# A change to a kernel

A Trainium2 kernel in raw Bass. Each change is traced through the code before it is run; then its result is given, and at the end why.

## The inputs

From the reference program:

~~~python
D_MODEL = 1024
BATCH = 1
SEQ = 512
DEPTH = 1
GRID_W = 64
CTX_LEN = 256
RMS_EPS = 1e-6
D_MIX = 2 * D_MODEL
HEAD_DIM = 64
SSD_WIDTH = D_MIX // 2
SSD_HEADS = SSD_WIDTH // HEAD_DIM
SSD_GROUPS = 4
SSD_HPG = SSD_HEADS // SSD_GROUPS
SSD_STATE = 128
SSD_CONV = 5
SSD_CHUNK = 128
SSD_CONV_DIM = SSD_WIDTH + 2 * SSD_GROUPS * SSD_STATE
HY_WIDTH = D_MIX - SSD_WIDTH
HY_HEADS = HY_WIDTH // HEAD_DIM
HY_ORDER = 2
HY_SHORT = 3
HY_EMB = 33
HY_BANDS = (HY_EMB - 1) // 2
HY_HIDDEN = 64
HY_TARGET = 1e-2
HY_FAST_DECAY = 0.3
HY_SLOW_DECAY = 1.5
HY_MAX_DECAY = math.log(HY_TARGET) / HY_FAST_DECAY
HY_MIN_DECAY = math.log(HY_TARGET) / HY_SLOW_DECAY
PEER_HEADS = 8
PEER_KEYS = 128
PEER_EXPERTS = PEER_KEYS * PEER_KEYS
PEER_TOPK = 16
PEER_DKEY = 256
PEER_BLOCK = 128
OFF_XBC = SSD_WIDTH
OFF_DT = OFF_XBC + SSD_CONV_DIM
OFF_HY = OFF_DT + 2 * SSD_HEADS
D_IN_PROJ = OFF_HY + (HY_ORDER + 1) * HY_WIDTH
DEPTH_2 = 2
ROPE_THETA = 10000.0
Q_BLOCK = 128
MLA_HEADS = 8
def setup_inputs(seed=0):
    out = dict(first_inputs(seed))
    for name, value in second_inputs(seed + 1).items():
        if name != "x":
            out[name + "_2"] = value
    return out
def setup_inputs(seed=0):
    import zlib
    import numpy as np
    out = dict(_drawn_inputs(seed))
    spreads = {}
    factors = {'ctx': 3.095,
     'norm1': 2.821,
     'ssd_conv_b': 3.69,
     'ssd_d': 8.0,
     'ssd_norm': 4.584,
     'hy_b1': 3.011,
     'hy_norm': 4.807,
     'final_norm': 2.749,
     'ctx_2': 3.59,
     'b_mod_2': 8.0,
     'ln1_g_2': 11.782,
     'ln1_b_2': 12.63,
     'ln2_g_2': 11.363,
     'ln2_b_2': 13.233,
     'ffn_conv_b_2': 38.386,
     'mla_q_norm_2': 8.0,
     'mla_w_qb_2': 7.876,
     'mla_kv_norm_2': 8.0,
     'mla_w_kvb_2': 2.805,
     'swa_sink_2': 64.0,
     'diff_lam_q1_2': 2.905,
     'diff_lam_k1_2': 5.572,
     'diff_lam_q2_2': 8.0,
     'diff_lam_k2_2': 8.0,
     'diff_subln_g_2': 64.0}
    for name, (base, spread) in spreads.items():
        noise = np.random.default_rng([zlib.crc32(name.encode()), seed]).standard_normal(out[name].shape)
        drawn = base * np.exp(spread * noise) if base else spread * noise
        out[name] = jnp.asarray(drawn.astype(out[name].dtype))
    for name, factor in factors.items():
        out[name] = (out[name] * factor).astype(out[name].dtype)
    return out
~~~

## The kernel

This version passes the check below. Parts that the changes do not touch are left out, as marked.

~~~python
import math
from contextlib import ExitStack
import numpy as np
import concourse.bass as bass
from concourse import mybir
F = mybir.dt.float32
FR = mybir.dt.float32r
U32 = mybir.dt.uint32
ALU = mybir.AluOpType
AF = mybir.ActivationFunctionType
AX = mybir.AxisListType.X
EPS = 1e-6
# ... lines 13 to 25 left out
SEG2, SEG1 = [(0, 512), (512, 768)], [(0, 512)]
# ... lines 27 to 30 left out
def bc(ap, axis, shape):
    return ap.unsqueeze(axis).to_broadcast(shape)
# ... lines 33 to 35 left out
    def up(self, *name):
        self.n += 1
        if name:
            self.name(*name)
        return self.sem, 1
# ... lines 41 to 43 left out
    def at(self, *name):
        return self.sem, 1 if self.table is None else self.table[name]
    def now(self):
        return self.sem, self.n
# ... lines 48 to 50 left out
    def up(self):
        self.n += 16
        return self.sem, 16
    def at(self, nth=1):
        return self.sem, 16 * nth
# ... lines 56 to 58 left out
    def wait_ge(self, *counts):
        for c in counts:
            if c is None:
                continue
            if isinstance(c, list):
                self.wait_ge(*c)
                continue
            sem, n = c
            if n > self.had.get(id(sem), 0):
                self.had[id(sem)] = n
                self.e.wait_ge(sem, n)
class Blank:
    def then_inc(self, sem, n):
        return self
# ... lines 73 to 79 left out
        self.nc, self.size, self.offset, self.at, self.names = nc, size, offset, 0, {}
    def take(self, name, n, dtype=F):
        self.at += -self.at % 8
        a, self.at = self.at, self.at + n
        assert self.at <= self.size, (name, self.at, self.size)
        key = f"{name}_{a}_{n}"
        if key not in self.names:
            self.names[key] = self.nc.alloc_sbuf_tensor_at(key, [128, n], dtype, offset=self.offset + 4 * a)
        return self.names[key][:, :]
# ... lines 89 to 92 left out
        self.ap, self.table, self.use, self.user, self.prev, self.ends, self.at = ap, table, {}, [None] * 8, {}, {}, {}
    def take(self, name, n=1, among=(0, 1, 2, 3, 4, 5, 6, 7)):
        i = self.at.get(among, 0)
        i += -i % n
        if i + n > len(among):
            i = 0
        self.at[among] = (i + n) % len(among)
        ids = among[i:i + n]
        assert ids[-1] - ids[0] == n - 1 and name not in self.use, name
        self.use[name] = ids
        self.prev[name] = [self.user[b] for b in ids]
        for b in ids:
            self.user[b] = name
        return self.of(name)
# ... lines 107 to 115 left out
class Ring:
# ... lines 117 to 124 left out
    def at(self, name):
        i = self.place[name]
        return self.sems[i % self.n], 16 * (i // self.n + 1)
# ... lines 128 to 130 left out
    def load(self, sp, last=None):
        while self.next < len(self.order) and (last is None or self.next <= self.place[last]):
            name, src, w, parts = self.order[self.next]
            if self.next >= self.n and self.table is not None:
                sp.wait_ge(*self.table[self.order[self.next - self.n][0]])
            sp.e.dma_start(self.of(name), src).then_inc(self.sems[self.next % self.n], 16)
            self.next += 1
# ... lines 138 to 192 left out
def project(k, pe, name, x, segs, M=128, each=None):
# ... lines 194 to 204 left out
def project_abreast(k, pe, names, x, segs, each, among=(0, 1, 2, 3, 4, 5, 6, 7)):
# ... lines 206 to 228 left out
def tensor_columns(k, pe, key, sources, n, w, among=(0, 1, 2, 3, 4, 5, 6, 7)):
# ... lines 230 to 236 left out
def tensor_along(k, pe, key, segs, among=(0, 1, 2, 3, 4, 5, 6, 7)):
# ... lines 238 to 264 left out
    m.at = k.base
# ... lines 266 to 278 left out
    m.at = sprev
# ... lines 280 to 283 left out
    m.at = k.rest
    k.f3 = v3(m.take("xin", 4096), 512)
    m.at = k.base
    k.c3 = v3(m.take("cin", 2048), 256)
    m.at = at_xl
    k.sqt, k.rstd1 = [m.take("sq1", 768) for _ in range(2)], m.take("rstd1", 768)
    m.at = at_BT
    k.mrow = m.take("mrow", 2048)
    k.wdt = [m.rounded("wdt", 256) for _ in range(2)]
    m.at = at_small
# ... lines 294 to 304 left out
    e, P, V, A, B, R = pe.e, k.P, k.V, k.A, k.B, k.R
# ... lines 306 to 369 left out
def vector_inproj(k, dv):
    e, P, V, A, B, R = dv.e, k.P, k.V, k.A, k.B, k.R
# ... lines 372 to 454 left out
    for j in range(16):
        raw, acc = k.raws[j % 2], k.accs[j % 2]
# ... lines 457 to 480 left out
def scalar_inproj(k, ac):
    e, P, V, A, B, R, W = ac.e, k.P, k.V, k.A, k.B, k.R, k.W
# ... lines 483 to 515 left out
    for j in range(16):
        raw, acc, si = k.raws[j % 2], k.accs[j % 2], k.sil[j % 3]
# ... lines 518 to 565 left out
    m.at = k.rest
# ... lines 567 to 571 left out
    m.at = k.rest + 6656
# ... lines 573 to 575 left out
    m.at = k.rest + 7424
# ... lines 577 to 580 left out
    for at in (5120, 7424):
        m.at = k.rest + at
# ... lines 583 to 586 left out
def tensor_ssd(k, pe):
    e, P, V, A, G, B, S = pe.e, k.P, k.V, k.A, k.G, k.B, k.sq
# ... lines 589 to 598 left out
    def both(c):
# ... lines 600 to 655 left out
    e, P, V, A, G, B, S = dv.e, k.P, k.V, k.A, k.G, k.B, k.sq
# ... lines 657 to 743 left out
    e, P, V, A, B = ac.e, k.P, k.V, k.A, k.B
# ... lines 745 to 755 left out
    e, P, V, A, G, S = po.e, k.P, k.V, k.A, k.G, k.sq
# ... lines 757 to 780 left out
def tensor_means(k, pe, key, n, sq, place, rows, among=(0, 1, 2, 3, 4, 5, 6, 7)):
# ... lines 782 to 796 left out
def tensor_back(k, pe, key, g, w, out, among=(0, 1, 2, 3, 4, 5, 6, 7)):
# ... lines 798 to 802 left out
    m.at = k.base + 12288
    k.v, k.x1, k.x2 = (v3(m.take(n, 4096), 512) for n in ("hv", "hx1", "hx2"))
    k.dft1, k.dft2, k.dft3 = m.take("dft1", 2304), m.take("dft2", 2048), m.take("dft3", 2048)
    at = m.at
    m.at = k.base + 24576
    k.zsq, k.zr = [m.take("zsq", 512) for _ in range(8)], m.take("zr", 512)
    m.at = at
# ... lines 810 to 816 left out
    m.at = top
# ... lines 818 to 822 left out
    m.at = k.base + 4096
# ... lines 824 to 831 left out
    e, P, V, A, G, B, R = pe.e, k.P, k.V, k.A, k.G, k.B, k.R
# ... lines 833 to 913 left out
def vector_hyena(k, dv):
    e, P, V, A, G, B, R = dv.e, k.P, k.V, k.A, k.G, k.B, k.R
# ... lines 916 to 932 left out
    for j in range(24):
        raw, acc = k.hraw[j % 2], k.hacc[j % 2]
# ... lines 935 to 1035 left out
    e, P, V, A, G, B, W = ac.e, k.P, k.V, k.A, k.G, k.B, k.W
# ... lines 1037 to 1073 left out
def pool_hyena(k, po):
    e, P, V, A, G, B, W = po.e, k.P, k.V, k.A, k.G, k.B, k.W
# ... lines 1076 to 1098 left out
    for n in range(4):
# ... lines 1100 to 1103 left out
        if n < 3:
# ... lines 1105 to 1111 stand in the diff
    dv.e.tensor_tensor_reduce(junk, w, crow[1], 1.0, 0.0, ALU.mult, ALU.add, mod[:, j, 1:2]).then_inc(*V.up())
# ... lines 1113 to 1118 stand in the diff
    k.crow0b = k.dft1[:, 0:1024]
    k.crow2a, k.junk2a = [k.dft1[:, 1024:2048], k.dft2[:, 0:1024]], k.dft2[:, 1024:2048]
def out_half(k, pe, j, i2):
    e, P, V, B, R = pe.e, k.P, k.V, k.B, k.R
# ... lines 1123 to 1151 left out
def vector_out(k, dv):
    e, P, V, A, B, R = dv.e, k.P, k.V, k.A, k.B, k.R
    m = k.mod1
    def step(j):
        w = R.of(("wmod", j))
# ... lines 1157 to 1163 stand in the diff
    step(24)
    step(25)
    vector_inverse(k, dv, "hyn", 16, k.KK[:, 0:512])
    for n in range(8):
        dv.wait_ge(P.at("hyn", "back", n))
# ... lines 1169 to 1178 stand in the diff
            step(i)
        for i in MODS_OUT[j]:
            modulated(k, dv, i, k.crow2a, k.junk2a)
        if j == 7:
            dv.wait_ge(V.now())
            e.tensor_tensor(m[:, 24:40, 0], m[:, 24:40, 0], k.vec["bmod"][:, 24:40], ALU.add).then_inc(*V.up())
            dv.wait_ge(V.now())
            e.scalar_tensor_tensor(out=k.pg2, in0=m[:, 32:40, 0], scalar=1.0, in1=k.vec["norm2"], op0=ALU.add, op1=ALU.mult).then_inc(*V.up())
# ... lines 1187 to 1191 left out
def scalar_out(k, ac):
    A, V, x2 = k.A, k.V, k.x2
    ac.wait_ge(k.crow[0].at(2))
    ac.e.activation(k.crow0b, k.crow0b, AF.Silu).then_inc(*A.up("crow0b"))
    for i in range(2):
        ac.wait_ge(k.crow[1 + i].at())
        ac.e.activation(k.crow2a[i], k.crow2a[i], AF.Silu).then_inc(*A.up("crow2a", i))
# ... lines 1199 to 1206 left out
def pool_out(k, po):
    po.wait_ge(k.P.at("K", 3, 3, 1))
    po.e.dma_start(k.crow0b, k.d["crow"][0]).then_inc(*k.crow[0].up())
    po.wait_ge(k.V.at("hout", 3), k.P.at("inv", 3, 3))
# ... lines 1211 to 1216 stand in the diff
    for j in range(1, 6):
# ... lines 1218 to 1230 left out
def lay_peer(k):
    m = k.mem
    m.at = k.base
    k.pfh, k.pfl = [m.rounded("pfh", 512) for _ in range(8)], [m.rounded("pfl", 512) for _ in range(8)]
    m.at = low = k.base + 12288
# ... lines 1236 to 1238 left out
    m.at = low
# ... lines 1240 to 1252 left out
    m.at = at1 + 5120
    k.EG.append(m.take("EG", 512))
    m.at = at1
    k.o1 = [m.take("o1", 512) for _ in range(NO)]
    k.o2 = [m.take("o2", 512) for _ in range(NO)]
    m.at = at2
    k.gl0 = [m.take("gl0", DENSE) for _ in range(6)]
    assert m.at <= at2 + 3072
    m.at = at2 + 3072
    k.stage = [m.take("stage", 4096) for _ in range(2)]
    m.at = k.base + 8192
# ... lines 1264 to 1270 left out
    m.at = 53184 - 6 * 1024 - 2048 * 7
# ... lines 1272 to 1292 stand in the diff
    e, P, V, A, G, B = pe.e, k.P, k.V, k.A, k.G, k.B
# ... lines 1294 to 1296 left out
    def scores(n):
        bank = B.take(("sc", n))
        pe.wait_ge(A.at("qs", n), k.ktl.at(), B.free(("sc", n)))
# ... lines 1300 to 1351 left out
def deal():
    cost, load, out = {"pool": 0.84, "scalar": 0.87, "vector": 0.29}, {"pool": 0.0, "scalar": 0.0, "vector": 0.0}, []
# ... lines 1354 to 1366 left out
    at = 128 + 4 * u % 128
    return k.sq["iota"].unsqueeze(1).to_broadcast([128, 4, 128]), bc(k.B.of(("eg", u // 32))[:, at:at + 4], 2, [128, 4, 128])
def top16(k, dv, groups):
    e, V = dv.e, k.V
# ... lines 1371 to 1383 left out
# ... lines 1384 to 1389 stand in the diff
    for j in range(10):
# ... lines 1391 to 1395 left out
        if j > 1 and j - 2 not in SECONDS:
            dv.wait_ge(A.at("n2", "hi", j - 2))
            e.scalar_tensor_tensor(out=k.pfl[j - 2], in0=k.pft[j - 2], scalar=m[:, 22 + j, 0:1], in1=k.pfh[j - 2].bitcast(F), op0=ALU.add,
# ... lines 1399 to 1409 left out
    def choose(tt):
# ... lines 1411 to 1413 left out
        for lo, hi, w, at in ((0, 4, 16, 0), (4, 16, 4, 64)):
            for hd in range(8):
                o = c3[:, hd, at:at + w * (hi - lo)].rearrange("p (i j) -> p i j", j=w)
                shape = [128, hi - lo, w]
                e.tensor_tensor(o, bc(v4_[:, hd, 0, lo:hi], 2, shape), bc(v4_[:, hd, 1, 0:w], 1, shape), ALU.add).then_inc(*V.up())
# ... lines 1419 to 1507 left out
    for u in range(SPREADS):
# ... lines 1509 to 1512 left out
        dv.wait_ge(P.at("sp", u - NO) if u >= NO else None)
# ... lines 1514 to 1527 left out
# ... lines 1528 to 1533 stand in the diff
        x = k.pft[j]
        ac.wait_ge(V.at("n2", "x", j))
        e.activation(k.pfh[j], x, AF.Identity, bias=k.mod1[:, 24 + j, 0:1]).then_inc(*A.up("n2", "hi", j))
        if j in SECONDS:
            ac.wait_ge(A.now())
            e.activation(x, x, AF.Identity, bias=k.mod1[:, 24 + j, 0:1]).then_inc(*A.up("n2", "g", j))
# ... lines 1540 to 1554 left out
    def gelu(n):
        ac.wait_ge(P.at(("U", n), 0), k.hkeep.at() if n > 5 else None)
# ... lines 1557 to 1606 left out
def pool_route(k, po):
    e, P, V, G, W, S = po.e, k.P, k.V, k.G, k.W, k.sq
# ... lines 1609 to 1613 left out
    e.dma_start(k.kt, k.d["subkeys"]).then_inc(*k.ktl.up())
    e.dma_start(k.d["hkeep"], k.h).then_inc(*k.hkeep.up())
    for n in range(1, 16):
        W.lo(po, ("wq", n))
    po.wait_ge(k.hkeep.at())
# ... lines 1619 to 1627 left out
    for u in range(SPREADS):
# ... lines 1629 to 1631 left out
        for i in range(4):
            q = 4 * u + i
            if OWN[q] == "pool":
                po.wait_ge(V.at("EG", u // 32), P.at("sp", u - NO) if u >= NO else None)
                e.tensor_scalar(k.o1[n][:, 128 * i:128 * i + 128], S["iota"], k.EG[0][:, q:q + 1], k.EG[2][:, q:q + 1], ALU.is_equal,
# ... lines 1637 to 1643 stand in the diff
    if n >= AHEAD:
# ... lines 1645 to 1654 left out
    e, P, V, A, G, B, W = pe.e, k.P, k.V, k.A, k.G, k.B, k.W
# ... lines 1656 to 1672 left out
    for gi in range(NG):
# ... lines 1674 to 1689 left out
def vector_experts(k, dv):
    e, P, V, A, B = dv.e, k.P, k.V, k.A, k.B
# ... lines 1692 to 1694 left out
    def up(n):
        b = n // 4
        G4 = k.Gb[b % 2].rearrange("p (c e t) -> p c e t", c=CHUNKS, e=4)
        x, y = gelus(k, n), products(k, n)
        dv.wait_ge(A.at("gelu", n), k.Gl[b % 2].at(b // 2 + 1))
        e.tensor_tensor(v3(y, 32), v3(x, 32), G4[:, :, n % 4, :], ALU.mult).then_inc(*V.up("act", n))
        dv.wait_ge(A.at("Ah", n), P.at("used", ("V", n - 4)) if n > 3 else None)
        e.tensor_tensor(k.Al[n % 4], y, k.Ah[n % 4].bitcast(F), ALU.subtract).then_inc(*V.up("A", n))
        if n >= AHEAD:
            B.over((("U", n), 0), V.now())
    def row(s):
# ... lines 1706 to 1708 left out
        dv.wait_ge(k.rowl[s % 4].at(s // 4 + 1))
# ... lines 1710 to 1729 left out
    for gi in range(NG):
        rows = chosen_rows(gi)
# ... lines 1732 to 1739 stand in the diff
                row(s)
        for n in (2 * gi, 2 * gi + 1):
# ... lines 1742 to 1748 stand in the diff
        if i % 3:
# ... lines 1750 to 1753 left out
    dv.wait_ge(k.hkeep.at(2))
# ... lines 1755 to 1762 left out
def scalar_experts(k, ac):
    e, P, V, A, B, W = ac.e, k.P, k.V, k.A, k.B, k.W
    everyone(k, ac, "route")
    def up(n):
        W.hi(ac, ("U", n))
        ac.wait_ge(P.at(("U", n), 0))
        e.activation(gelus(k, n), B.of((("U", n), 0))[:, 0:DENSE], AF.Gelu).then_inc(*A.up("gelu", n))
        if n < AHEAD:
            B.over((("U", n), 0), A.now())
# ... lines 1772 to 1776 left out
    ac.wait_ge(k.stl[0].at(6), k.stl[1].at(5))
    rounded(0)
    rounded(1)
    for gi in range(NG):
        for n in (2 * gi + 2, 2 * gi + 3):
            if AHEAD <= n < 128:
                ac.wait_ge(V.at("act", EARLY - 1))
# ... lines 1784 to 1792 stand in the diff
# ... lines 1793 to 1808 left out
def pool_experts(k, po):
    e, G, W, V = po.e, k.G, k.W, k.V
    everyone(k, po, "route")
    po.wait_ge(k.stl[0].at(6), k.stl[1].at(5))
    def row(s):
# ... lines 1814 to 1817 left out
        at = bass.IndirectOffsetOnAxis(ap=which, axis=0)
# ... lines 1819 to 1826 stand in the diff
# ... lines 1827 to 1831 left out
    e.dma_start(k.X[:, :, 0:512], k.d["hkeep"]).then_inc(*k.hkeep.up())
    e.dma_start(k.X[:, :, 512:768], k.d["ctxT2"]).then_inc(*k.ctxl.up())
# ... lines 1834 to 1837 left out
    m.at = k.base
# ... lines 1839 to 1843 left out
    for key in ("ff0", "od", "ff1"):
        c = k.lnv[key] = Kernel()
        c.gain, c.bias = [m.take("lng", 8) for _ in range(2)], [m.take("lnb", 8) for _ in range(2)]
# ... lines 1847 to 1856 left out
def vector_gains(k, dv, key, m, j0, segs, g, b):
    e, V, c = dv.e, k.V, k.lnv[key]
    for s in range(len(segs)):
        sc = m[:, j0 + 8:j0 + 16, s]
        e.scalar_tensor_tensor(out=c.gain[s], in0=sc, scalar=1.0, in1=g, op0=ALU.add, op1=ALU.mult).then_inc(*V.up())
        e.scalar_tensor_tensor(out=c.bias[s], in0=sc, scalar=1.0, in1=b, op0=ALU.add, op1=ALU.mult).then_inc(*V.up())
    e.tensor_scalar(c.ga, g, ALPHA, None, ALU.mult).then_inc(*V.up())
    e.tensor_scalar(c.ba, b, ALPHA, None, ALU.mult).then_inc(*V.up())
    dv.wait_ge(V.now())
    for s in range(len(segs)):
        e.tensor_tensor(c.bias[s], c.bias[s], m[:, j0:j0 + 8, s], ALU.add).then_inc(*V.up())
    V.name(key, "gains")
def vector_apply(k, dv, key, src, segs, tmp, fh, fl):
    e, V, c = dv.e, k.V, k.lnv[key]
# ... lines 1871 to 1891 left out
    e, A, c = ac.e, k.A, k.lnv[key]
# ... lines 1893 to 1907 left out
    e, V, c = dv.e, k.V, k.lnv[key]
# ... lines 1909 to 1919 left out
    e, V = dv.e, k.V
# ... lines 1921 to 1929 left out
        ac.e.activation(x, x, AF.Identity, bias=k.vec["ln2b"][:, 8 + j:9 + j]).then_inc(*k.A.up("out", j, "last"))
# ... lines 1931 to 1957 left out
    e, V, B = dv.e, k.V, k.B
# ... lines 1959 to 1967 left out
    e, A, n = ac.e, k.A, segs[-1][1]
# ... lines 1969 to 1976 left out
def tensor_residual(k, pe, key, wname, x3, segs, sqt, total, each=None):
# ... lines 1978 to 1989 left out
def project_in(k, pe, name, x, segs, each=None, among=(0, 1, 2, 3, 4, 5)):
    hi, lo = k.W.pair(name)
    pe.wait_ge(k.W.split(name))
    for s, (a, b) in enumerate(segs):
        bank = k.B.take((name, s), 1, among)
        pe.wait_ge(k.B.free((name, s)))
        for q in range(8):
            if each is not None:
                pe.wait_ge(each(q))
# ... lines 1999 to 2007 stand in the diff
            dv.wait_ge(k.P.at((wname, j), s))
            e.scalar_tensor_tensor(out=x, in0=B.of(((wname, j), s))[:, 0:b - a], scalar=m[:, jg + j, s:s + 1], in1=x, op0=ALU.mult,
                                   op1=ALU.add).then_inc(*V.up(key, "res", j, s))
            B.over(((wname, j), s), V.now())
    vector_norm(k, dv, key, segs)
def scalar_residual(k, ac, key, wname, segs, sqt, total, alpha):
    n = segs[-1][1]
    for j in range(8):
        x = k.X[:, j, 0:n]
        if alpha:
            ac.e.mul(x, x, ALPHA).then_inc(*k.A.up(key, "alpha", j))
# ... lines 2019 to 2024 left out
        m.at = k.top
# ... lines 2026 to 2034 left out
    e, P, V, A, G, B, W, f = pe.e, k.P, k.V, k.A, k.G, k.B, k.W, k.ff[i]
    key = "ff%d" % i
    everyone(k, pe, before)
    fx = lambda q, s: (f.fh[q][:, segs[s][0]:segs[s][1]], f.fl[q][:, segs[s][0]:segs[s][1]])
    def up(gi):
        for j in (2 * gi, 2 * gi + 1):
            if j == 0:
                project_abreast(k, pe, [("gate", i, j), ("up", i, j)], fx, segs, lambda q: second_made(k, key, q), SIX)
                continue
            project_in(k, pe, ("gate", i, j), fx, segs, None, EIGHT)
            project_in(k, pe, ("up", i, j), fx, segs, None, EIGHT)
# ... lines 2046 to 2068 left out
    for gi in range(11):
# ... lines 2070 to 2077 left out
    for gi in (0, 1, 2, 4, 5, 6, 7, 8, 9):
# ... lines 2079 to 2086 left out
def vector_feed(k, dv, i, segs, m, before, after):
    e, P, V, A, G, B, f = dv.e, k.P, k.V, k.A, k.G, k.B, k.ff[i]
    key, n = "ff%d" % i, segs[-1][1]
    prev = "res%d" % i
    everyone(k, dv, before)
# ... lines 2092 to 2098 stand in the diff
    vector_apply(k, dv, key, prev, segs, f.four, f.fh, f.fl)
    vector_keep(k, dv, key, n)
    def up(gi):
        for j in (2 * gi, 2 * gi + 1):
            raw, acc, x = f.raws[j % 2], f.accs[j % 2], f.hid[j % 2]
            w = k.vec["fcw"][:, 66 * i + 3 * j:66 * i + 3 * j + 3]
            dv.wait_ge(A.at(key, "raw", j))
            for base, (a, b) in zip((1, 517), segs):
                o, w0 = acc[:, a:b], b - a
                e.tensor_scalar(o, raw[:, base:base + w0], w[:, 0:1], k.vec["fcb"][:, 22 * i + j:22 * i + j + 1], ALU.mult, ALU.add).then_inc(*V.up())
                for q in (1, 2):
                    dv.wait_ge(V.now())
                    e.scalar_tensor_tensor(out=o, in0=raw[:, base + q:base + q + w0], scalar=w[:, q:q + 1], in1=o, op0=ALU.mult, op1=ALU.add).then_inc(*V.up())
            V.name(key, "conv", j)
            dv.wait_ge(A.at(key, "silu", j))
            for s, (a, b) in enumerate(segs):
                dv.wait_ge(P.at(("up", i, j), s))
                e.tensor_tensor(x[:, a:b], acc[:, a:b], B.of((("up", i, j), s))[:, 0:b - a], ALU.mult).then_inc(*V.up())
                B.over((("up", i, j), s), V.now())
            V.name(key, "hid", j)
            dv.wait_ge(A.at(key, "hh", j), P.at("used", ("down", i, j - 4)) if j > 3 else None)
            e.tensor_tensor(f.hl[j % 4], x, f.hh[j % 4].bitcast(F), ALU.subtract).then_inc(*V.up(key, "hl", j))
            mods(("up", i, j))
# ... lines 2122 to 2132 left out
    for gi in range(11):
# ... lines 2134 to 2136 left out
        if i == 0 and gi == 9:
            dv.wait_ge(V.now())
            for c, w in enumerate((48, 16)):
                e.tensor_tensor(m1[:, 0:w, c], m1[:, 0:w, c], k.vec["bmod2"][:, 48:48 + w], ALU.add).then_inc(*V.up())
# ... lines 2141 to 2144 left out
def scalar_feed(k, ac, i, segs, m, before, after):
    e, P, V, A, G, B, W, f = ac.e, k.P, k.V, k.A, k.G, k.B, k.W, k.ff[i]
    key = "ff%d" % i
# ... lines 2148 to 2150 left out
    def up(gi):
        for j in (2 * gi, 2 * gi + 1):
            raw, acc, x = f.raws[j % 2], f.accs[j % 2], f.hid[j % 2]
            if j:
                W.hi(ac, ("gate", i, j))
            for s, (off, (a, b)) in enumerate(zip((2, 518), segs)):
                ac.wait_ge(P.at(("gate", i, j), s), V.at(key, "conv", j - 2) if j > 1 else G.at(key, "raw"))
                e.copy(raw[:, off:off + b - a], B.of((("gate", i, j), s))[:, 0:b - a]).then_inc(*A.up())
                B.over((("gate", i, j), s), A.now())
            A.name(key, "raw", j)
            ac.wait_ge(V.at(key, "conv", j))
            e.activation(acc, acc, AF.Silu).then_inc(*A.up(key, "silu", j))
            W.hi(ac, ("up", i, j))
            ac.wait_ge(V.at(key, "hid", j), P.at("used", ("down", i, j - 4)) if j > 3 else None)
            e.copy(f.hh[j % 4], x).then_inc(*A.up(key, "hh", j))
# ... lines 2166 to 2180 stand in the diff
    scalar_norm(k, ac, key, segs, f.four, f.raws[0])
    A.name("end", after)
def pool_feed(k, po, i, segs, before, after):
    e, G, W, f = po.e, k.G, k.W, k.ff[i]
# ... lines 2185 to 2191 stand in the diff
        e.memset(r, 0.0).then_inc(*G.up())
    G.name(key, "raw")
    def up(gi):
        for j in (2 * gi, 2 * gi + 1):
            if j:
                W.lo(po, ("gate", i, j))
            W.lo(po, ("up", i, j))
# ... lines 2199 to 2201 left out
    up(0)
# ... lines 2203 to 2209 stand in the diff
    po.wait_ge(k.V.at(key, "conv", 20))
# ... lines 2211 to 2220 left out
        self.key, self.units, self.p, self.PT, self.st = key, units, P, PT, st
# ... lines 2222 to 2229 left out
    e, P, B, u, key = pe.e, k.P, k.B, at.units[i], at.key
# ... lines 2231 to 2257 left out
    s, before = at.s(i, w), 2 * i + w - len(at.st)
# ... lines 2259 to 2265 left out
def tensor_attend(k, pe, at, ready, prepare):
    e, P, V, A, B, key = pe.e, k.P, k.V, k.A, k.B, at.key
# ... lines 2268 to 2275 left out
    def values(i):
        u = at.units[i]
        ob = B.take((key, "o", i), 1, (6, 7))
        pe.wait_ge(A.at(key, "pt", i, 0), A.at(key, "pt", i, 1), B.free((key, "o", i)))
        many = u.keys // 128
        for c in range(many):
            for w in range(2):
                ins = mm(e, ob[64 * w:64 * w + 64, 0:128], u.vals[w][c], at.pt(i, w)[:, 128 * c:128 * c + 128], c == 0, c == many - 1)
        ins.then_inc(*P.up(key, "o", i))
# ... lines 2285 to 2294 left out
def vector_attend(k, dv, at, prepare):
    e, P, V, A, B, key = dv.e, k.P, k.V, k.A, k.B, at.key
# ... lines 2297 to 2303 left out
    def values(i):
        o = at.units[i].out
        dv.wait_ge(A.at(key, "o", i))
        e.tensor_tensor(o[1], B.of((key, "o", i))[:, 0:128], o[0].bitcast(F), ALU.subtract).then_inc(*V.up(key, "o", i))
        B.over((key, "o", i), V.now())
# ... lines 2309 to 2318 left out
def scalar_attend(k, ac, at, prepare):
    e, P, V, A, B, key = ac.e, k.P, k.V, k.A, k.B, at.key
# ... lines 2321 to 2324 left out
        n, before = at.units[i].keys, at.last_values(i, w)
# ... lines 2326 to 2328 left out
    def values(i):
        ac.wait_ge(P.at(key, "o", i))
        e.copy(at.units[i].out[0], B.of((key, "o", i))[:, 0:128]).then_inc(*A.up(key, "o", i))
        B.over((key, "o", i), A.now())
# ... lines 2333 to 2350 left out
def tensor_differ(k, pe, at):
    e, P, V, A, G, B, key = pe.e, k.P, k.V, k.A, k.G, k.B, at.key
# ... lines 2353 to 2364 left out
    def values(i):
        u = at.units[i]
        pe.wait_ge(A.at(key, "pt", i), V.at(key, "pt", i), A.at(key, "o", i - 1) if i else None)
        for c in range(6):
            ins = mm(e, tail[:, 512:640], u.vals[0][c], at.PT[i % 2][:, 128 * c:128 * c + 128], c == 0, c == 5)
        ins.then_inc(*P.up(key, "o", i))
# ... lines 2371 to 2380 left out
    e, P, V, A, B, key = dv.e, k.P, k.V, k.A, k.B, at.key
# ... lines 2382 to 2406 left out
def scalar_differ(k, ac, at):
    e, P, V, A, G, B, key = ac.e, k.P, k.V, k.A, k.G, k.B, at.key
# ... lines 2409 to 2417 left out
    def values(i):
        ac.wait_ge(P.at(key, "o", i))
        e.copy(at.units[i].out, B.of((key, "tail"))[:, 512:640]).then_inc(*A.up(key, "o", i))
        if at.units[i].done:
            at.units[i].done(ac)
# ... lines 2423 to 2444 left out
def vector_rotate(k, dv, name, sin, tmp, before, p=128):
# ... lines 2446 to 2448 left out
def pool_rotate(k, po, name, x, cos, tmp, p=128):
# ... lines 2450 to 2455 left out
def lay_even(k):
    m, f = k.mem, Kernel()
    k.ev = f
    m.at = at_in = k.top + -k.top % 8
# ... lines 2460 to 2462 left out
    Vm1, f.wkv, f.rope = m.take("Vm", 3072), m.take("wkv", 1024), m.take("rope", 2048)
    f.Vm = v3(Vm1, 512)
    f.tmp = m.take("rtmp", 512)
    f.P = [m.take("P", 768) for _ in range(3)]
# ... lines 2467 to 2470 left out
    m.at = at_in + 4 * 768
    f.kb += [m.take("kb", 768) for _ in range(2)]
    f.Pm = f.P + [m.take("Pm", 768) for _ in range(2)]
    m.at = at_in + 13 * 768
# ... lines 2475 to 2486 left out
    for i in range(4):
        for qt in range(6):
            lo, hi, qs = max(qt - 1, 0), min(qt + 1, 3), slice(128 * qt, 128 * qt + 128)
            pieces, masks, tiles = [], [], [4, 5] + (list(range(lo, hi + 1)) if qt < 4 else [])
            for kv in range(2):
# ... lines 2492 to 2494 left out
                if qt < 4:
                    pieces[kv].append((ql, f.ks[ps, 128 * lo:128 * lo + 256], 256, 256))
                    if hi - lo == 2:
                        pieces[kv].append((ql, f.ks[ps, 128 * hi:128 * hi + 128], 512, 128))
            if 0 < qt < 4:
                masks.append((256, "bandlo"))
            if qt < 3:
                masks.append((256 + 128 * (hi - lo), "bandhi"))
            units.append(Unit(pieces, [[f.Vs[:, c, 64 * kv:64 * kv + 64] for c in tiles] for kv in range(2)], (f.fh[4 + i][:, qs], f.fl[4 + i][:, qs]),
                              masks, [k.row["sink"][:, i + 4 * kv:i + 4 * kv + 1] for kv in range(2)]))
# ... lines 2505 to 2510 stand in the diff
    for j in range(n):
        pe.wait_ge(k.A.at(key, "sq", j))
        for s, (a, b) in enumerate(SEG2):
# ... lines 2514 to 2516 left out
def vector_rms(k, dv, key, n, out):
    for s, (a, b) in enumerate(SEG2):
# ... lines 2519 to 2532 left out
def evacuate(k, ac, name, out, p=128, segs=SEG2, split=True, times=None):
    if split:
        k.W.hi(ac, name)
    for s, (a, b) in enumerate(segs):
        ac.wait_ge(k.P.at(name, s))
        if times is not None:
            ac.e.mul(out[0:p, a:b], k.B.of((name, s))[0:p, 0:b - a], times).then_inc(*k.A.up("ev", name, s))
# ... lines 2540 to 2542 left out
def next_head(i):
    return 2 * (i // 6) + 2 + i % 6 // 2 if i < 18 and i % 6 in (0, 2) else None
def last_scores(k, h):
    return k.P.at("eva", "s", 6 * ((h - 4) // 2) + 5, 1) if h > 3 else None
def tensor_even(k, pe):
    e, P, V, A, G, B, W, f = pe.e, k.P, k.V, k.A, k.G, k.B, k.W, k.ev
# ... lines 2549 to 2578 left out
    def prepare(h):
        w = k.R.of(("wqb", h))
        pe.wait_ge(k.R.at(("wqb", h)))
        for s, (a, b) in enumerate(SEG2):
            bank = B.take(("qb", h, s), 1, SIX)
            pe.wait_ge(B.free(("qb", h, s)))
            for i2 in range(2):
                i = mm(e, bank[0:96, 0:b - a], w[:, 96 * i2:96 * i2 + 96], f.qa[:, i2, a:b], i2 == 0, i2 == 1)
            i.then_inc(*P.up("qb", h, s))
        k.R.over(("wqb", h), P.now())
        tensor_rotate(k, pe, ("qb", h), f.qb[h % 4][0:96, 0:512], "r96", A.at("qb", h, 0), 96, SIX)
        for s, (a, b) in enumerate(SEG2):
            bank = B.take(("kb", h, s), 1, SIX)
            pe.wait_ge(B.free(("kb", h, s)))
            mm(e, bank[0:64, 0:b - a], f.wkv[:, 64 * h:64 * h + 64], f.kva[:, a:b]).then_inc(*P.up("kb", h, s))
# ... lines 2594 to 2599 left out
    tensor_residual(k, pe, "res0", "about", fx, SEG2, f.four, f.P[0])
    P.name("end", "res0")
def vector_even(k, dv):
    e, P, V, A, G, B, f, m = dv.e, k.P, k.V, k.A, k.G, k.B, k.ev, k.mods2[0]
# ... lines 2604 to 2610 left out
    for j in range(10):
        if j < 8:
            x = f.aff[j % 4]
            dv.wait_ge(V.at("X0", j), second_made(k, "ev", j - 4) if j > 3 else None)
# ... lines 2615 to 2619 left out
        if j > 1 and j - 2 not in SECONDS:
            dv.wait_ge(A.at("ev", "hi", j - 2), V.at("ev", "x", j - 2))
            e.tensor_tensor(f.fl[j - 2], f.aff[(j - 2) % 4], f.fh[j - 2].bitcast(F), ALU.subtract).then_inc(*V.up("ev", "f", j - 2))
# ... lines 2623 to 2625 left out
    for j in range(2):
        e.scalar_tensor_tensor(out=f.qa[:, j, :], in0=f.qa[:, j, :], scalar=k.vec["qn"][:, j:j + 1], in1=rstd, op0=ALU.mult, op1=ALU.mult).then_inc(*V.up())
    V.name("qa")
    vector_rms(k, dv, "kvn", 1, rstd)
    e.scalar_tensor_tensor(out=f.kva, in0=f.kva, scalar=k.vec["kvn"], in1=rstd, op0=ALU.mult, op1=ALU.mult).then_inc(*V.up("kva"))
    vector_rotate(k, dv, "kr", f.s96, f.tmp, k.ropel.at(), 96)
    before = G.at("rot", "kr")
    for j in range(4):
        vector_rotate(k, dv, ("qs", j), f.s128, f.tmp, before)
        before = G.at("rot", ("qs", j))
# ... lines 2636 to 2638 left out
    def prepare(h):
        vector_rotate(k, dv, ("qb", h), f.s96, f.tmp, G.at("rot", ("qb", h - 1)) if h else None, 96)
        dv.wait_ge(last_scores(k, h))
# ... lines 2642 to 2653 stand in the diff
    everyone(k, ac, "first")
    W.hi(ac, ("abin", 0))
    ac.wait_ge(k.ctxl.at())
    for j in range(8):
        ac.wait_ge(V.at("X0", j))
        for s, (a, b) in enumerate(SEG2):
            e.activation(f.fh[j][:, a:b], k.X[:, j, a:b], AF.Identity, scale=k.ones16[:, 8 * s + j:8 * s + j + 1], bias=m[:, j, s:s + 1]).then_inc(*A.up())
        A.name("ev", "hi", j)
# ... lines 2662 to 2668 left out
    for c in range(6):
        ac.wait_ge(P.at("Vm", c), second_made(k, "ev", 7), second_made(k, "ev", 6), [G.at("ev", "f", j) for j in SECONDS])
# ... lines 2671 to 2682 left out
    def prepare(h):
        q, kk = f.qb[h % 4], f.kb[h % 4]
        ac.wait_ge(last_scores(k, h))
        for s, (a, b) in enumerate(SEG2):
            ac.wait_ge(P.at("qb", h, s))
            e.mul(q[0:96, a:b], B.of(("qb", h, s))[0:96, 0:b - a], 96 ** -0.5).then_inc(*A.up("qb", h, s))
            B.over(("qb", h, s), A.now())
        for s, (a, b) in enumerate(SEG2):
            ac.wait_ge(P.at("kb", h, s))
            e.copy(kk[0:64, a:b], B.of(("kb", h, s))[0:64, 0:b - a]).then_inc(*A.up("kb", h, s))
            B.over(("kb", h, s), A.now())
# ... lines 2694 to 2706 left out
        e.tensor_tensor(f.fl[j], f.aff[j % 4], f.fh[j].bitcast(F), ALU.subtract).then_inc(*G.up("ev", "f", j))
# ... lines 2708 to 2731 left out
    m.at = k.top + -k.top % 8
# ... lines 2733 to 2741 left out
    m.at = low
    f.O = v3(m.take("O", 4096), 512)
    f.P, f.P2 = [m.take("Pd", 768) for _ in range(3)], [m.take("Pe", 768) for _ in range(2)]
# ... lines 2745 to 2982 left out
def _arrays(p):
# ... lines 2984 to 2989 left out
    a["crow"] = np.tile(np.stack([p["c"][0], p["c_2"][0], p["c_ctx_2"]])[:, None], (1, 128, 1))
# ... lines 2991 to 3068 left out
    def up(gi):
        t = []
        for j in (2 * gi, 2 * gi + 1):
            t += [(("gate", i, j), d["wgate"][22 * i + j], 1024, 4, 6, 0), (("up", i, j), d["wup"][22 * i + j], 1024, 4, 6, 0)]
        return t
# ... lines 3074 to 3078 left out
def load_order(d, W, tiles):
# ... lines 3080 to 3083 left out
    def raw(name, s, w=1024, parts=128):
        order.append((name, s, w, parts))
# ... lines 3086 to 3097 left out
    for j in range(24):
        use(("win", 24 + j))
        if j == 4:
            raw("zpos", d["zpos"], 512, 33)
            raw("hyw1", d["hyw12"][:, 0:64], 64, 64)
        if j == 11:
            raw("hyw2", d["hyw12"][:, 64:192], 128, 64)
    for n, (hf, od) in enumerate(ORDER_HY):
        raw(("hyw3", n), d["hyw3"][od, hf], 512)
        for i in range(2):
# ... lines 3108 to 3117 stand in the diff
            for n in MODS_OUT[j]:
                raw(("wmod2", 0, n), d["wmod2"][n])
# ... lines 3120 to 3122 left out
        use(("U", n))
# ... lines 3124 to 3140 stand in the diff
def tensor_program(k, pe):
# ... lines 3142 to 3188 left out
def sync_program(k, sp):
    e, R, W, A, V, gd = sp.e, k.R, k.W, k.A, k.V, k.d["gates"]
    R.load(sp, ("U", FIRST + 7))
    for ch in range(CHUNKS):
        sp.wait_ge(A.at("sp", 8 * ch + 7))
        e.dma_start(gd[ch], k.stage[ch % 2]).then_inc(*k.stl[ch % 2].up())
        if ch == 0:
            R.load(sp, ("U", AHEAD - 1))
        if ch == 9:
            R.load(sp, ("V", 1))
    R.load(sp, ("V", 3))
    sp.wait_ge(k.stl[0].at(6), k.stl[1].at(5))
    everyone(k, sp, "route")
    for b in range(32):
        t = 4 * b - 5
        if t > 0:
            due = W.when[("U", t + 1)] if t > 113 else [n for v in range(t) for n in W.when[("V", v)]]
# ... lines 3206 to 3211 stand in the diff
        e.dma_start(k.out[:, j, :], k.X[:, j, 0:512]).then_inc(*k.outl.up())
    sp.wait_ge(k.outl.at(8))
def lay(k, nc):
# ... lines 3215 to 3234 left out
    for s in range(8):
        m.at = 53184 - 6 * 1024 - 2048 * (s + 1)
        k.pairs.append(m.rounded("pair", 2048))
# ... lines 3238 to 3242 left out
    lay_second(k)
# ... lines 3244 to 3250 stand in the diff
    k.P, k.V, k.A, k.G = (Sig(sems[n], t.get(n)) for n in ("tensor_done", "vector_done", "scalar_done", "pool_done"))
    k.B = Banks(psum, t.get("banks"))
    tiles = tile_order(k.d)
# ... lines 3254 to 3261 stand in the diff
        sems = {n: ctx.enter_context(nc.semaphore(n)) for n in ("tensor_done", "vector_done", "scalar_done", "pool_done")}
        sems["ring_loaded"] = [ctx.enter_context(nc.semaphore(f"ring_loaded{i}")) for i in range(6)]
        for n, many in LOADS:
            sems[n] = [ctx.enter_context(nc.semaphore(f"{n}_loaded{i}")) for i in range(many)]
        psum = ctx.enter_context(nc.psum_tensor("psum", [128, 4096], F))
# ... lines 3267 to 3290 left out
def kernel(**inputs):
    import concourse.bacc as bacc
    from concourse.bass_utils import run_bass_kernel_spmd as run
    nc = bacc.Bacc("TRN2", target_bir_lowering=False, num_devices=1)
# ... lines 3295 to 3300 stand in the diff
    r = run(nc, [arrays], core_ids=[0]).results[0]["out"]
    return np.ascontiguousarray(np.asarray(r).transpose(2, 1, 0).reshape(1, 512, 1024))
~~~

## The check

Each version is built for the chip and then run in the instruction-level simulator with its race detector on. The run must end, and the outputs must be finite and agree with the reference within bounds. A version can fail by a data race, a semaphore race, a deadlock, NaN or inf, wrong values, a read of memory that it has not written, or a refusal by the build. The simulator fills memory that was never written with NaN and refuses most reads of bytes that still belong to an earlier tile.

## Change 1, to the kernel above

~~~diff
--- before.py
+++ after.py
@@ -1105,7 +1105,7 @@
             filters(n + 1)
     G.name("end", "hyena")
 STEPS_OUT = ((28, 29), (30,), (31, 32), (33,), (34, 35), (36,), (37,), (38, 39))
-MODS_OUT = ((8,), (9,), (10,), (11,), (12,), (13,), (14, 15, 16, 17, 18, 19), (20, 21, 22, 23))
+MODS_OUT = ((5,), (6,), (7,), (8,), (9,), (10,), (11, 12, 13), (14, 15))
 def modulated(k, dv, j, crow, junk, ready=None):
     V, w, mod = k.V, k.R.of(("wmod2", 0, j)), k.mods2[0]
     dv.wait_ge(k.R.at(("wmod2", 0, j)), ready, V.now())
@@ -1113,6 +1113,9 @@
     dv.wait_ge(V.now())
     dv.e.tensor_tensor_reduce(w, w, crow[0], 1.0, 0.0, ALU.mult, ALU.add, mod[:, j, 0:1]).then_inc(*V.up())
     k.R.over(("wmod2", 0, j), V.now())
+def biased(k, dv, a, b):
+    m, bias = k.mods2[0][:, a:b, :], k.vec["bmod2"][:, a:b]
+    dv.e.tensor_tensor(m, m, bc(bias, 2, [128, b - a, 2]), ALU.add).then_inc(*k.V.up())
 def lay_out(k):
     k.mem.at = k.base + 8192
     k.h = v3(k.mem.take("h", 4096), 512)
@@ -1157,7 +1160,7 @@
         dv.wait_ge(R.at(("wmod", j)), A.at("crow0b"))
         e.tensor_tensor_reduce(w, w, k.crow0b, 1.0, 0.0, ALU.mult, ALU.add, m[:, j, 0:1]).then_inc(*V.up())
         R.over(("wmod", j), V.now())
-    for j in range(6):
+    for j in range(2):
         modulated(k, dv, j, k.crow2a, k.junk2a, A.at("crow2a", 1))
     vector_means(k, dv, "hyn", 8, 16, k.KK[:, 0:512])
     e.tensor_copy(v3(k.KK[0:16, 512:1536], 64), bc(k.sq["ident"][0:16, 0:16], 2, [16, 16, 64])).then_inc(*V.up())
@@ -1169,10 +1172,11 @@
         e.scalar_tensor_tensor(out=k.x2[:, n, :], in0=k.x2[:, n, :], scalar=k.vec["hy_norm"][:, n:n + 1], in1=B.of(("hyn", "back", n)),
                                op0=ALU.mult, op1=ALU.mult).then_inc(*V.up("hyn", "x2", n))
         B.over(("hyn", "back", n), V.now())
+        if n == 1:
+            for j in range(2, 5):
+                modulated(k, dv, j, k.crow2a, k.junk2a)
     step(26)
     step(27)
-    modulated(k, dv, 6, k.crow2a, k.junk2a)
-    modulated(k, dv, 7, k.crow2a, k.junk2a)
     dv.wait_ge(k.xin[0].at(2))
     for j in range(8):
         for i in STEPS_OUT[j]:
@@ -1211,6 +1215,9 @@
     for i in range(2):
         po.e.dma_start(k.crow2a[i], k.d["crow"][1 + i]).then_inc(*k.crow[1 + i].up())
     po.e.dma_start(k.h, k.d["xT"]).then_inc(*k.xin[0].up())
+    po.wait_ge(k.A.at("crow2a", 1))
+    for i in range(2):
+        po.e.dma_start(k.d["csil"][i], k.crow2a[i]).then_inc(*k.csave.up())
     pool_squares(k, po, "sq2", k.psum, k.psq)
     k.G.name("end", "out")
 def pool_squares(k, po, key, total, sq):
@@ -1272,21 +1279,13 @@
     k.sel_rows = [m.take("selrow", 1024) for _ in range(4)]
     m.at = low
     k.Ah, k.Al = [m.rounded("Ah", DENSE) for _ in range(4)], [m.rounded("Al", DENSE) for _ in range(4)]
-    at3 = m.at
-    k.junk2b = m.take("junk", 1024)
-    m.at = at3
     k.gl, k.pr = [m.take("gl", DENSE) for _ in range(3)], [m.take("pr", DENSE) for _ in range(3)]
     k.Gb = [m.take("Gb", 4 * DENSE) for _ in range(2)]
     k.acc = m.take("acc", 1024)
-    both = m.at
     k.tok = [m.take("tok", 1024) for _ in range(3)] + [k.acc]
     m.at += 192
     k.acc2 = m.take("acc2", 1024)
     assert m.at <= at2 - 776 - 128
-    m.at = both
-    k.crow2b = [m.take("crow", 1024)]
-    m.at += 1216
-    k.crow2b.append(m.take("crow", 1024))
     m.at = low + 4096
     k.fsq, k.fsum = [m.take("fsq", 512) for _ in range(4)], m.take("fsum", 512)
 def tensor_route(k, pe):
@@ -1384,6 +1383,7 @@
 def vector_route(k, dv):
     e, P, V, A, G, B, S = dv.e, k.P, k.V, k.A, k.G, k.B, k.sq
     everyone(k, dv, "out")
+    dv.wait_ge(k.csave.at(2))
     m, h = k.mod1, k.h
     vector_column(k, dv, "n2", 4, EPS)
     dv.wait_ge(P.at("n2", "rb", 0))
@@ -1528,6 +1528,7 @@
 def scalar_route(k, ac):
     e, P, V, A, B, W = ac.e, k.P, k.V, k.A, k.B, k.W
     everyone(k, ac, "out")
+    ac.wait_ge(k.csave.at(2))
     W.hi(ac, ("wq", 0))
     scalar_column(k, ac, "n2", 4)
     for j in range(8):
@@ -1637,7 +1638,6 @@
                                 ALU.mult).then_inc(*G.up("o1", u, i))
     G.name("end", "route")
 NG = 64
-MODS = {20 + 4 * i: 24 + i for i in range(24)}
 def ups(gi):
     return [n for n in (2 * gi + 2, 2 * gi + 3) if AHEAD <= n < 128]
 def gelus(k, n):
@@ -1732,8 +1732,6 @@
         for i, t in enumerate((2 * gi, 2 * gi + 1)):
             if AHEAD <= t + 2 < 128:
                 k.W.vector_lo(dv, ("U", t + 2))
-            if t in MODS:
-                modulated(k, dv, MODS[t], k.crow2b, k.junk2b, A.at("crow2b", 1))
             if t + 2 < 128:
                 up(t + 2)
             for s in rows[0:len(rows) // 2] if i == 0 else rows[len(rows) // 2:]:
@@ -1742,7 +1740,7 @@
             k.W.vector_lo(dv, ("V", n))
     V.name("acc")
     dv.wait_ge(V.now())
-    e.tensor_tensor(k.mods2[0], k.mods2[0], bc(k.vec["bmod2"][:, 0:48], 2, [128, 48, 2]), ALU.add).then_inc(*V.up())
+    biased(k, dv, 0, 16)
     dv.wait_ge(V.now())
     vector_affine_scale(k, dv, "ev", k.mods2[0], 0, SEG2, P.at("used", ("U", 127)))
     for i, (tt, hf) in enumerate(SIDES):
@@ -1784,9 +1782,6 @@
                 up(n)
             if n < 128:
                 rounded(n)
-        for i in range(2 if gi == 4 else 0):
-            ac.wait_ge(k.crow[3 + i].at())
-            e.activation(k.crow2b[i], k.crow2b[i], AF.Silu).then_inc(*A.up("crow2b", i))
         ac.wait_ge(V.at("act", 5) if gi == 3 else None)
         for n in (2 * gi, 2 * gi + 1):
             W.hi(ac, ("V", n))
@@ -1819,8 +1814,6 @@
         e.indirect_dma_start(out=k.sel_rows[s % 4], out_offset=None, in_=table, in_offset=at).then_inc(*k.rowl[s % 4].up())
     for s in range(4):
         row(s)
-    for i in range(2):
-        e.dma_start(k.crow2b[i], k.d["crow"][1 + i]).then_inc(*k.crow[3 + i].up())
     for n in range(FIRST + len(BESIDE), AHEAD):
         W.lo(po, ("U", n))
     for s in range(4, 2 * ROWS_OF):
@@ -1999,9 +1992,10 @@
             i = trio(pe.e, bank[:, 0:b - a], (hi[:, 128 * q:128 * q + 128], lo[:, 128 * q:128 * q + 128]), x(q, s), q == 0, q == 7)
         i.then_inc(*k.P.up(name, s))
     k.P.name("used", name)
-def vector_residual(k, dv, key, wname, m, jg, segs, alpha):
+def vector_residual(k, dv, key, wname, m, jg, segs, alpha, meanwhile=lambda j: None):
     e, V, B = dv.e, k.V, k.B
     for j in range(8):
+        meanwhile(j)
         dv.wait_ge(k.A.at(key, "alpha", j) if alpha else None)
         for s, (a, b) in enumerate(segs):
             x = k.X[:, j, a:b]
@@ -2092,7 +2086,7 @@
     def mods(t):
         for s, j in FEED_MODS.get(t, ()):
             w = k.R.of(("wmod2", 1, s, j))
-            dv.wait_ge(k.R.at(("wmod2", 1, s, j)), A.at("crow2c", 1 - s))
+            dv.wait_ge(k.R.at(("wmod2", 1, s, j)), k.crow[3].at(2 - s))
             e.tensor_tensor_reduce(w, w, f.crow, 1.0, 0.0, ALU.mult, ALU.add, m1[:, j, s:s + 1]).then_inc(*V.up("mods2", 1, s, j))
             k.R.over(("wmod2", 1, s, j), V.now())
     m1 = k.mods2[1]
@@ -2166,15 +2160,8 @@
     def down(gi):
         for j in (2 * gi, 2 * gi + 1):
             W.hi(ac, ("down", i, j))
-    def crow(n):
-        ac.wait_ge(k.crow[5].at(n + 1))
-        e.activation(f.crow, f.crow, AF.Silu).then_inc(*A.up("crow2c", n))
-    if i == 0:
-        crow(0)
     up(0)
     for gi in range(11):
-        if i == 0 and gi == 4:
-            crow(1)
         if gi < 10:
             up(gi + 1)
         down(gi)
@@ -2185,7 +2172,7 @@
     key, n = "ff%d" % i, segs[-1][1]
     everyone(k, po, before)
     if i == 0:
-        e.dma_start(f.crow, k.d["crow"][2]).then_inc(*k.crow[5].up())
+        e.dma_start(f.crow, k.d["csil"][1]).then_inc(*k.crow[3].up())
     W.lo(po, ("gate", i, 0))
     pool_seconds(k, po, key, n, f.four, f.fh, f.fl)
     for r in f.raws:
@@ -2203,7 +2190,7 @@
     for gi in range(11):
         if i == 0 and gi == 4:
             po.wait_ge(k.V.at("mods2", 1, 1, 15))
-            e.dma_start(f.crow, k.d["crow"][1]).then_inc(*k.crow[5].up())
+            e.dma_start(f.crow, k.d["csil"][0]).then_inc(*k.crow[3].up())
         if gi < 10:
             up(gi + 1)
         down(gi)
@@ -2505,6 +2492,11 @@
     f.at = Attention("eva", units, lambda i, w: (f.Pm if i < 24 else f.Pw)[(2 * i + w) % 6], f.PT, k.st)
     f.sqt = f.P[1:3]
     f.four = f.P[1:3] + f.PT[0:2]
+    f.crow, f.junk = [Vm1[:, 1024 * i:1024 * i + 1024] for i in range(2)], Vm1[:, 2048:3072]
+MODS_EVEN = {28 + 2 * i: j for i, j in enumerate((16, 17, 18, 19, 20, 21, 22, 23, 40))}
+MODS_RES = [j for j in range(24, 40)] + [41, 42, 43, 44, 45, 46, 47]
+def beside(j):
+    return MODS_RES[3 * j + min(j, 2):3 * j + 3 + min(j + 1, 2)] if j < 7 else []
 def tensor_rms(k, pe, key, n, sq, mean):
     for s, (a, b) in enumerate(SEG2):
         k.B.take((key, s))
@@ -2642,12 +2634,28 @@
         e.tensor_copy(f.kb[h % 4][64:96, :], f.kr[64:96, :]).then_inc(*V.up("kb", h))
     prepare(0)
     prepare(1)
-    vector_attend(k, dv, f.at, lambda i: prepare(next_head(i)) if next_head(i) else None)
+    def between(i):
+        if next_head(i):
+            prepare(next_head(i))
+        if i in MODS_EVEN:
+            dv.wait_ge(k.cev[0].at(), k.cev[1].at())
+            modulated(k, dv, MODS_EVEN[i], f.crow, f.junk)
+    vector_attend(k, dv, f.at, between)
     V.name("end", "evat")
     everyone(k, dv, "evat")
     e.tensor_tensor(k.sel, k.sq["ident"][:, 0:1], k.sq["ident"][:, 64:65], ALU.add).then_inc(*V.up())
-    vector_gains(k, dv, "ff0", m, 24, SEG2, k.vec["ln1g"][:, 0:8], k.vec["ln1b"][:, 0:8])
-    vector_residual(k, dv, "res0", "about", m, 16, SEG2, True)
+    dv.wait_ge(V.now())
+    biased(k, dv, 16, 24)
+    dv.wait_ge(V.now())
+    def while_projected(j):
+        for t in beside(j):
+            modulated(k, dv, t, f.crow, f.junk)
+        if j == 7:
+            dv.wait_ge(V.now())
+            biased(k, dv, 24, 48)
+            dv.wait_ge(V.now())
+            vector_gains(k, dv, "ff0", m, 24, SEG2, k.vec["ln1g"][:, 0:8], k.vec["ln1b"][:, 0:8])
+    vector_residual(k, dv, "res0", "about", m, 16, SEG2, True, while_projected)
     V.name("end", "res0")
 def scalar_even(k, ac):
     e, P, V, A, G, B, W, f, m = ac.e, k.P, k.V, k.A, k.G, k.B, k.W, k.ev, k.mods2[0]
@@ -3108,10 +3116,10 @@
             raw(("dec", n, i), d["dec"][hf, i])
     for t, (j, i) in enumerate([(j, i) for i in range(2) for j in range(6)] + [(6, 0), (6, 1), (7, 0), (7, 1)]):
         raw(("wout", j, i), d["wout"][j, i])
+        for n in (0, 1) if t == 4 else (2, 3, 4) if t == 5 else ():
+            raw(("wmod2", 0, n), d["wmod2"][n])
         for n in {4: (24, 25), 5: (26,), 6: (27,)}.get(t, ()):
             raw(("wmod", n), d["wmod"][n - 16])
-        for n in range(6) if t == 3 else (6, 7) if t == 6 else ():
-            raw(("wmod2", 0, n), d["wmod2"][n])
         if i:
             for n in STEPS_OUT[j]:
                 raw(("wmod", n), d["wmod"][n - 16])
@@ -3124,17 +3132,19 @@
     for gi in range(64):
         for n in ups(gi):
             use(("U", n))
-        if 2 * gi in MODS:
-            raw(("wmod2", 0, MODS[2 * gi]), d["wmod2"][MODS[2 * gi]])
         for n in (2 * gi, 2 * gi + 1):
             use(("V", n))
     for j in ABIN:
         use(("abin", j))
     for h in range(8):
         raw(("wqb", h), d["wqb"][h], 192)
+    for j in MODS_EVEN.values():
+        raw(("wmod2", 0, j), d["wmod2"][j])
     at = [t[0] for t in tiles].index(("about", 0))
     for t in tiles[at:]:
         use(t[0])
+        for j in beside(t[0][1]) if t[0][0] == "about" else ():
+            raw(("wmod2", 0, j), d["wmod2"][j])
         for s, j in FEED_MODS.get(t[0], ()):
             raw(("wmod2", 1, s, j), d["wmod2"][48 + j])
     return order
@@ -3206,6 +3216,10 @@
             R.load(sp, due[-1] if due else None)
             sp.wait_ge(V.at("act", t))
         e.dma_start(v3(k.Gb[b % 2], 128), gd[:, :, 128 * b:128 * b + 128].rearrange("c p x -> p c x")).then_inc(*k.Gl[b % 2].up())
+    R.load(sp, ("wqb", 7))
+    sp.wait_ge(k.P.at("eva", "o", 23), k.csave.at(2))
+    for i in range(2):
+        e.dma_start(k.ev.crow[i], k.d["csil"][i]).then_inc(*k.cev[i].up())
     R.load(sp)
     for j in range(8):
         sp.wait_ge(A.at("out", j, "last"))
@@ -3244,7 +3258,7 @@
     k.fx = lambda q, s: (k.fh[q], k.fl[q]) if s == 0 else (k.ch[q], k.cl[q])
     k.px = lambda q, s: (k.pfh[q], k.pfl[q])
     k.ux = lambda q, s: (k.pfh[q][:, 0:DENSE], k.pfl[q][:, 0:DENSE])
-LOADS = [("cl3", 3), ("xin", 2), ("crow", 6), ("dft", 4), ("stl", 2), ("Gl", 2), ("ktl", 1), ("hkeep", 1), ("ctxl", 1), ("ropel", 1), ("wkvl", 1), ("rowl", 4),
+LOADS = [("cl3", 3), ("xin", 2), ("crow", 4), ("csave", 1), ("cev", 2), ("dft", 4), ("stl", 2), ("Gl", 2), ("ktl", 1), ("hkeep", 1), ("ctxl", 1), ("ropel", 1), ("wkvl", 1), ("rowl", 4),
          ("rope1l", 1), ("outl", 1)]
 def count(k, sems, psum, tables):
     t = tables or {}
@@ -3254,8 +3268,8 @@
     k.W = Weights(k, tiles, k.pairs)
     k.R = Ring(k.raw_ring, sems["ring_loaded"], load_order(k.d, k.W, tiles), t.get("ring"))
     loads = {n: [Load(s) for s in sems[n]] for n, _ in LOADS}
-    k.cl3, k.xin, k.crow, k.dft, k.stl, k.Gl, k.rowl = (loads[n] for n in ("cl3", "xin", "crow", "dft", "stl", "Gl", "rowl"))
-    k.ktl, k.hkeep, k.ctxl, k.ropel, k.wkvl, k.rope1l, k.outl = (loads[n][0] for n in ("ktl", "hkeep", "ctxl", "ropel", "wkvl", "rope1l", "outl"))
+    k.cl3, k.xin, k.crow, k.cev, k.dft, k.stl, k.Gl, k.rowl = (loads[n] for n in ("cl3", "xin", "crow", "cev", "dft", "stl", "Gl", "rowl"))
+    k.ktl, k.hkeep, k.ctxl, k.ropel, k.wkvl, k.rope1l, k.outl, k.csave = (loads[n][0] for n in ("ktl", "hkeep", "ctxl", "ropel", "wkvl", "rope1l", "outl", "csave"))
     k.consts = [t.at() for t in k.cl3]
 def build(nc, d, out):
     with ExitStack() as ctx:
@@ -3295,6 +3309,7 @@
     arrays = _arrays(inputs)
     d = {n: nc.dram_tensor(n, a.shape, F, kind="ExternalInput").ap() for n, a in arrays.items()}
     d["gates"] = nc.dram_tensor("gates", (CHUNKS, 128, 4096), F, kind="Internal").ap()
+    d["csil"] = nc.dram_tensor("csil", (2, 128, 1024), F, kind="Internal").ap()
     d["hkeep"] = nc.dram_tensor("hkeep", (128, 8, 512), F, kind="Internal").ap()
     out = nc.dram_tensor("out", (128, 8, 512), F, kind="ExternalOutput").ap()
     build(nc, d, out)
~~~

### Trace

1. The diff, hunk by hunk.
   - `MODS_OUT` becomes 5..10, (11,12,13), (14,15). `biased` is added, which adds `bmod2` to a column range of `mods2[0]`.
   - `vector_out`: mods 0,1 first, then 2,3,4 inside the "hyn" loop at n==1. Mods 6,7 leave the spot after `step(27)`.
   - `pool_out`: two stores of `crow2a` to DRAM `csil`, on `csave`.
   - `lay_peer`: `junk2b` and `crow2b` go.
   - Route: vector and scalar wait for `csave.at(2)`.
   - Experts: `MODS`, the `crow2b` loads and their Silu go. The bias covers columns 0..15.
   - `vector_residual` gains `meanwhile`.
   - Feed: `f.crow` comes from `csil` on `crow[3]`, and Silu `crow2c` goes.
   - Even layer: `f.crow` and `f.junk` alias `Vm1`. Nine mods run in attention, 23 beside "about", with biases 16..24 and 24..48. Gains move to j==7.
   - `load_order` is reordered, `sync_program` loads `ev.crow`, and the semaphore lists and `csil` tensor change.

2. Is each of the 48 columns made exactly once, before its reader? Out: 0,1 then 2,3,4 then 5..15, which is 16 columns. `MODS_EVEN` values are 16..23 and 40, nine columns. `MODS_RES` is 24..39 and 41..47, 23 columns. `beside(0)` is [0:4], `beside(1)` [4:8], `beside(2)` [8:11], and so on to `beside(6)` [20:23]; `beside(7)` is empty. The total is 48, none twice.

3. Biases. `biased(k, dv, 0, 16)` comes after `dv.wait_ge(V.now())`, and columns 0..15 were made in the out phase. The residual reads `m[:, jg + j, s:s + 1]` with jg=16, so 16..23; `biased(k, dv, 16, 24)` sits between two `V.now()` waits ahead of it. Gains read 24..39, made by j=6 and biased at j==7 ahead of `vector_gains`, with waits on both sides. Same-engine read-after-write on VectorE needs that semaphore, as the Trainium skill's VectorE page warns, and it is present. Columns 40..47 get their bias in 24..48. The operand `bc(bias, 2, [128, b - a, 2])` matches the m slice [128, b-a, 2].

4. Do the gains come too late? The residual loop at j==7 still precedes `vector_norm`, and `vector_apply` for "ff0" runs later in `vector_feed`. The name `(key, "gains")` is still recorded, only later in V.

5. Ring order against vector order in the out phase. New order: wout(4,0), m0, m1, wmod24, wmod25, wout(5,0), m2, m3, m4, wmod26, wout(0,1), wmod27, 28, 29, m5. The vector takes 0, 1, 24, 25, 2, 3, 4, 26, 27, 28, 29, 5: the same sequence.
   With six slots, m1 needs wout(0,0) released, wmod24 needs (1,0), wmod25 needs (2,0), m2 needs (4,0), m3 needs m0, and m4 needs m1. m2 adds a new requirement: TensorE must have used wout(4,0) before the vector passes n==1, otherwise "back" n≥4 could wait for banks while m2 waits for a slot. TensorE's order (lines 1123 to 1151) is left out. wout(4,0) now loads ahead of the mods, and its own slot depends on an item older than wout(0,0), so no printed line makes it late. This remains a possible but unshown deadlock.

6. The saves. Is `crow2a` already Silu'd and complete? Pool waits for `A.at("crow2a", 1)`, and ScalarE is strict FIFO, so item 0 is done too. The wait cannot cycle: the scalar needs only `crow[0..2]` loads, which pool issued earlier. Both stores raise `csave`, and the waiters want 32, the full sum, which an intermediate count cannot meet. The DMA page's warning about two DMAs sharing a semaphore concerns waiting for the first one alone.

7. Who overwrites `crow2a` while the stores read it? It lies at base+25600..26624 and base+26880..27904. `vector_route` and `scalar_route` wait for `csave`. Pool's own printed route writes to SBUF are `k.kt`, lo splits into `pairs`, and `o1` after `V.at("EG", ...)`, which follows the vector's wait. For `k.kt`, a DMA on pool itself, the address is in left-out lines. Nothing printed places `kt` on those bytes. TensorE writes PSUM only. Sync's ring is its own region.

8. Values of `csil`. `csil[i]` holds Silu of `crow[1+i]`. Feed takes `csil[1]` first, formerly `crow[2]`, then `csil[0]`, formerly `crow[1]`. `k.crow[3].at(2 - s)` gives 16 for s=1 and 32 for s=0. The second load waits for `V.at("mods2", 1, 1, 15)`, so the count of 16 cannot be completed by the second DMA. Index 3 fits `("crow", 4)`; the users of indices 4 and 5 are gone.
   Is the DRAM write ordered before pool's feed read? Sync waits for `csave.at(2)` before the `cev` loads, the vector waits for `cev`, and pool waits for the earlier phase through `everyone`. Ordered.

9. `ev.crow` on `Vm1`: 3 × 1024 = 3072, exactly Vm's size. The MLA units are 0..23 and the window units read `f.Vs`. Sync waits for `P.at("eva", "o", 23)`, and matmuls complete in program order, so the reads of Vm are finished. The vector's junk writes follow `k.cev[0].at(), k.cev[1].at()`, hence also that point. Could a later buffer such as `f.Pw`, used for i ≥ 24, share those bytes? Its layout is in left-out lines; printed `f.four` and `f.sqt` use P and PT, allocated after Vm.

10. Deadlock in attention. Sync first runs `R.load(sp, ("wqb", 7))`, so heads 0..7 get weights, and only then waits for "o" 23. The vector first needs `cev` at i=28, after it has freed the banks that unit 23 needs. Ring items 16.. follow wqb, which TensorE frees. The keys 28..44 lie below the 48 units.

11. Deadlock in the residual. Order of the calls in `load_order`: `use` of about 0, four mods, `use` of about 1, four mods, then three mods each after about 2 to about 6. At trip 0 the vector takes beside(0), which needs about 0 released by its splits, not by the residual. At trip 3 beside(3) precedes the wait for `P.at(("about", 3), s)`, and about 4 needs only mods already taken. At trip 7 there are none. No cycle. The splits' exact place is left out, but the sync pause before "about" matters only if a split were demanded before unit 23.

12. Removed blocks. The experts lose the waits `A.at("crow2b", 1)` and `k.crow[3 + i].at()`, which protected only the buffers that went. `tok` still follows `acc`. `crow2c` had its reader in `mods`, now changed. The ring drops the expert mods together with their consumers.

13. Weighing: columns, biases, ring order, semaphore totals and DRAM ordering all close on printed lines. The riskiest new access is the load over `Vm1`, closed by `sp.wait_ge(k.P.at("eva", "o", 23), k.csave.at(2))`. What remains are unseen addresses (`kt`, `Pw`) and TensorE's place for wout(4,0). The forecast is a pass, with a race as the likeliest alternative.

Verdict before the run: it passes the check (chance of passing: 74 in 100).

### Result

The version passed the check. It also gave the right result on a Trainium2 chip.

## Why change 1 passed

A near version read memory that it had not written, or went out of bounds:

~~~text
RuntimeError: Attempt to read data for sbuf tensor mods_3056_96_53 (id: 10) accessed memory that's partially uninitialized
~~~

From that version to this one:

~~~diff
--- before.py
+++ after.py
@@ -2497,5 +2497,5 @@
 MODS_RES = [j for j in range(24, 40)] + [41, 42, 43, 44, 45, 46, 47]
 def beside(j):
-    return MODS_RES[3 * j + (j > 0):3 * j + 4] if j < 7 else []
+    return MODS_RES[3 * j + min(j, 2):3 * j + 3 + min(j + 1, 2)] if j < 7 else []
 def tensor_rms(k, pe, key, n, sq, mean):
     for s, (a, b) in enumerate(SEG2):
~~~

The change spreads the 48 columns of `mods2[0]` over three places, and `biased(k, dv, 24, 48)` then reads all of columns 24 to 47. It could most easily have broken where those columns are dealt out.

`MODS_RES` holds 16 columns (24 to 39) and 7 more (41 to 47), 23 in all. Column 40 comes from `MODS_EVEN`. The passing line `MODS_RES[3 * j + min(j, 2):3 * j + 3 + min(j + 1, 2)]` gives [0:4], [4:8], [8:11], [11:14], [14:17], [17:20] and [20:23], so every entry is used once.

The near version's `MODS_RES[3 * j + (j > 0):3 * j + 4]` gives [0:4], [4:7], [7:10] and so on up to [19:22]. That is 22 entries. The last, column 47, is never computed. `load_order` calls the same `beside`, so loads and uses still match and nothing hangs.

The message names tensor `mods_3056_96_53` as "partially uninitialized". Its 96 fits 48 columns times 2. It does not name the instruction. The likely reader is the bias at j==7, the first printed read that covers column 47. The deciding rule comes from the check and the message: memory never written may not be read by a VectorE instruction such as this bias.

The trace in hindsight. The forecast was right. Step 2 decided it: it ran `beside` to [20:23] and counted 23 and 48, which is exactly where the near version fails with 22. Step 3 supplies the reads that need those columns. One clause of step 11 does not hold: with six slots, none of the four columns of `beside(0)` reuses the slot of about 0. Step 9's words that P and PT are "allocated after Vm" are printed for `f.P` only; PT's place is in left-out lines. Steps 5, 7 and 11 also lean on left-out lines, and so does step 10 on the order within `vector_attend`. The pass settles, for the simulator, the doubts over `kt`, `Pw` and the place of wout(4,0). Step 13 named the load over `Vm1` as the riskiest access; the near run shows the column split was the more fragile place.

To carry over. When a change deals computed columns out over loop trips by slice formulas and one later instruction reads the whole range, expand every slice and count the union against that range. Matching loads and uses that share the formula hide a dropped entry.
